# A change to a kernel

A Trainium2 kernel in raw Bass. Each change is traced through the code before it is run; then its result is given, and at the end why.

## The inputs

From the reference program:

~~~python
D_MODEL = 1024
BATCH = 1
SEQ = 512
DEPTH = 2
N_MIXERS = 2
PLE_DIM = 256
CONV_DIM = D_MODEL
CONV_WIDTH = 31
HEAD_DIM = 64
HEADS_PER_GROUP = 8
DILATION_GROUPS = ((128, 1), (512, 4), (2048, 16))
N_GROUPS = len(DILATION_GROUPS)
QKV_DIM = N_GROUPS * HEADS_PER_GROUP * HEAD_DIM
ATTN_OUT_DIM = HEADS_PER_GROUP * HEAD_DIM
BLOCK = 128
ROPE_THETA = 500000.0
ROT_DIM = HEAD_DIM // 4
EPS = 1e-6
NEG_INF = -1e30
N_CONV_LAYERS = (DEPTH + 1) // 2
N_ATTN_LAYERS = DEPTH // 2
OUT_SCALE = (2.0 * DEPTH) ** -0.5
PLE_SCALE = 0.5
DEPTH_2 = 1
CHUNK = 64
ATT_HEADS = 8
ATT_KV_HEADS = 2
ATT_HEAD_DIM = 64
IDX_HEADS = 8
IDX_HEAD_DIM = 64
TOPK_MAX = 256
Q_BLOCK = 128
MLSTM_HEADS = 4
MLSTM_QK_DIM = 64
MLSTM_V_DIM = 128
CONV_WIDTH_2 = 4
MIX_A = ATT_HEADS * ATT_HEAD_DIM
MIX_B = MLSTM_HEADS * MLSTM_V_DIM
D_FF = 2816
D_IN = sum(SPLIT_WIDTHS)
_drawn_inputs = setup_inputs
def setup_inputs(seed=0):
    out = dict(first_inputs(seed))
    for name, value in second_inputs(seed + 1).items():
        if name != "x":
            out[name + "_2"] = value
    return out
def setup_inputs(seed=0):
    import zlib
    import numpy as np
    out = dict(_drawn_inputs(seed))
    spreads = {}
    factors = {'norm_g': 7.191,
     'conv_dw_b': 5.406,
     'conv_ln_g': 8.0,
     'conv_ln_b': 8.0,
     'attn_q_norm': 8.0,
     'attn_k_norm': 8.0,
     'ple_norm_g': 33.731,
     'ffn1_norm_2': 5.276,
     'mix_norm_2': 3.849,
     'q_norm_2': 94.389,
     'k_norm_2': 92.637,
     'idx_k_norm_2': 112.232,
     'conv_b_2': 28.871,
     'b_i_2': 200.0,
     'b_f_2': 39.472,
     'm_head_norm_2': 64.0,
     'ffn2_norm_2': 23.702}
    for name, (base, spread) in spreads.items():
        noise = np.random.default_rng([zlib.crc32(name.encode()), seed]).standard_normal(out[name].shape)
        drawn = base * np.exp(spread * noise) if base else spread * noise
        out[name] = __import__('jax').numpy.asarray(drawn.astype(out[name].dtype))
    for name, factor in factors.items():
        out[name] = (out[name] * factor).astype(out[name].dtype)
    return out
~~~

## The kernel

This version passes the check below. Parts that the changes do not touch are left out, as marked.

~~~python
from collections import defaultdict
from contextlib import ExitStack, contextmanager
import numpy as np
import concourse.bass as bass
from concourse import mybir
P = 128
S = 512
D = 1024
KC = D // P
RING = 4
AHEAD = 3
EPS = 1e-6
NEG = -1e30
TAKEN = -3e38
CONV_W = 31
D_FF = 2816
FF = D_FF // P
HEAD = 64
GROUPS = 3
TOPK = 128
MH = 4
# ... lines 22 to 31 left out
for _name, _n in (("norm_g0", 8), ("norm_g1", 8), ("ple_g0", 8), ("ple_g1", 8), ("taps", 8 * 32), ("ln_g", 8),
                  ("ln_b", 8), ("q_norm", 1), ("k_norm", 1), ("ffn1", 8), ("mix", 8), ("q_norm2", 1),
                  ("k_norm2", 1), ("idx_norm", 1), ("q_pair", 1), ("k_pair", 1), ("turn", 1), ("conv2", 4 * 4), ("conv2_b", 4), ("m_head", 4), ("ffn2", 8),
                  ("b_i", 1), ("b_f", 1), ("inv_freq", 1), ("eps", 1), ("w_mq", 4 * 64), ("w_mk", 4 * 64)):
    PARAMS[_name] = _at
    _at += _n
# ... lines 38 to 44 stand in the diff
TILES = (32, 4, 8, 8, 40, 4, 8, 2 * FF, 24, 28, 16, 4, 8, 2 * FF, 24)
TILES0 = [sum(TILES[:n]) for n in range(15)]
READ0 = [4 + sum(READS[:n]) for n in range(15)]
LAST = 14
# ... lines 49 to 59 left out
class Counts:
    def __init__(self):
        self.n, self.rate, self.i = defaultdict(int), {}, None
    def at(self, sem, off=0):
        v = self.n.get(sem, 0) + off
        if self.i is not None and self.rate.get(sem, 0):
# ... lines 66 to 69 left out
    def up(self, sem, by=1):
        self.n[sem] = self.n.get(sem, 0) + by
        return self.at(sem)
    @contextmanager
    def repeat(self, eng, times, rates):
        before = dict(self.n)
# ... lines 76 to 80 left out
        made = {s: v - before.get(s, 0) for s, v in self.n.items() if v != before.get(s, 0)}
# ... lines 82 to 109 left out
def build(nc, weights, x_in, ple_in, pos_in, params_in, consts_in, masks_in, out, spill):
    ctx = ExitStack()
    with ctx:
        def sb(name, shape, dt=F32):
            return ctx.enter_context(nc.sbuf_tensor(name, shape, dt))
        def sem(name):
            return ctx.enter_context(nc.semaphore(name))
        sb("edge", [P, LINE - LINE // 4])
        X = sb("X", [P, KC, S])
# ... lines 119 to 121 left out
        H_hi, H_lo = scope(("H_hi", [P, KC, S], F32R), ("H_lo", [P, KC, S], F32R))
# ... lines 123 to 126 left out
        w_raw = sb("w_raw", [P, RING, D])
        w_hi = sb("w_hi", [P, RING, D], F32R)
        w_lo = sb("w_lo", [P, RING, D])
        par = sb("par", [P, PARAM_ROW])
        con = sb("con", [P, NCONST])
        sq = sb("sq", [P, 2, S])
        tmp = sb("tmp", [P, 2, S])
        var = sb("var", [P, S])
        r0 = sb("r0", [P, S])
        rs = sb("rs", [P, S])
        rx = sb("rx", [P, S])
        ps = ctx.enter_context(nc.psum_tensor("ps", [P, 8, S], F32))
        def const(name, n=P):
            return con[:, CONSTS[name]:CONSTS[name] + n]
        def col(name, j=0, n=1):
            return par[:, PARAMS[name] + j:PARAMS[name] + j + n]
        ident = const("ident")
        ones = const("ones")
        head_ones = const("head_ones")
        with ExitStack() as s_first:
# ... lines 147 to 149 left out
            with ExitStack() as s_conv:
                cv_Y, cv_G, pl_raw, pl_hi, pl_lo = [s_conv.enter_context(nc.sbuf_tensor(n, [P, m, S], dt)) for n, m, dt in (
                    ("cv_Y", KC, F32), ("cv_G", KC, F32), ("pl_raw", 4, F32), ("pl_hi", 4, F32R), ("pl_lo", 4, F32R))]
                cv_sg, cv_a, cv_yh, cv_yl, cv_acc = scope(
# ... lines 154 to 165 left out
        with ExitStack() as s_mix:
# ... lines 167 to 173 left out
            with ExitStack() as s_ml:
                ml_U, ml_k, ml_m, ml_h, ml_EB, ml_cT = [s_ml.enter_context(nc.sbuf_tensor(n, sh, F32)) for n, sh in (
# ... lines 176 to 182 left out
        landed = [sem(f"landed{i}") for i in range(RING)]
        x_loaded = [sem(f"x_loaded{q}") for q in range(4)]
        par_loaded, late_loaded, con_loaded, ple_loaded, mask_loaded, pos_loaded = (sem(n) for n in (
            "par_loaded", "late_loaded", "con_loaded", "ple_loaded", "mask_loaded", "pos_loaded"))
# ... lines 187 to 189 left out
        lo_landed = [sem(f"lo_landed{i}") for i in range(RING)]
        tile_done = sem("tile_done")
        read_out = sem("read_out")
        ended = {e: sem(f"ended_{e}") for e in ("act", "dve", "pe", "pool")}
# ... lines 194 to 199 stand in the diff
        x_squared = sem("x_squared")
        x_summed = sem("x_summed")
        x_totalled = sem("x_totalled")
        x_new = sem("x_new")
# ... lines 204 to 213 left out
        split_lo = sem("split_lo")
# ... lines 215 to 257 left out
                if v and s not in (tile_done, read_out, "prep", "tile") and s not in landed + lo_landed:
# ... lines 259 to 306 left out
        def attention_over(k, chunk=(), unit=(), step=()):
            for kind, sems in (("chunk", chunk), ("unit", unit), ("step", step)):
                for s in sems:
                    k.n[s] = k.n.get(s, 0) + TIMES[kind]
        def bank_of(tile):
            return tile % 4
        def value_rows(c, g):
            return at_SG[:, c % 2, :] if g == 1 else tmp[:, 1, :]
        def slot_bank(j):
            return 7 * (j % 2)
        def chunk(t, j):
            return t[:, bass.ds(j, 1), :]
        def flat(ap):
# ... lines 320 to 327 stand in the diff
            n_tiles = sum(TILES)
            with sp.Fori(1, n_tiles // RING) as i:
                for u in range(RING):
                    sp.wait_ge(lo_landed[u], 16 * i)
                    sp.dma_start(w_raw[:, u, :], weights[RING * i + u]).then_inc(landed[u], 16)
            for n in range(n_tiles // RING * RING, n_tiles + AHEAD):
                sp.wait_ge(lo_landed[n % RING], 16 * (n // RING))
                sp.dma_start(w_raw[:, n % RING, :], weights[n % N_TILES]).then_inc(landed[n % RING], 16)
            for m in range(KC):
                sp.wait_ge(read_out, READ0[LAST] + m + 1)
                sp.dma_start(out[:, m:m + 1, :], X[:, m:m + 1, :]).then_inc(stored, 16)
            sp.wait_ge(stored, 16 * KC)
        @block.gpsimd
        def _(pool):
            def low(n):
# ... lines 343 to 348 stand in the diff
            pool.wait_ge(dve_out, PAIR_CLEARED)
            for c in range(4):
                for j in range(SLOTS):
                    if j in QK_TILES:
# ... lines 353 to 358 left out
                        for h in range(2):
                            for to, of in ((0, 8), (8, 0)):
                                pool.dma_start(at_pair[h * HEAD + to:h * HEAD + to + 8, n % 2, :],
                                               raw[h * HEAD + of:h * HEAD + of + 8, :]).then_inc(pair_loaded[n % 2], 16)
# ... lines 363 to 366 left out
        def _(act):
            k = Counts()
            k.up(x_summed)
            def link(instr):
                instr.then_inc(act_chain, 1)
# ... lines 372 to 386 stand in the diff
                n = k.n.get(sq_done, 0)
                if n >= 2:
                    act.wait_ge(sq_used, k.at(sq_done, -1))
                act.activation(sq[:, n % 2, :], src, ACT.Square).then_inc(sq_done, 1)
                k.up(sq_done)
            def logs():
                act.preload_act_table_set("natural_log_exp_and_others")
            def guess(bank, scale, made=None, times=1):
                made = x_totalled if made is None else made
# ... lines 396 to 402 stand in the diff
                act.wait_ge(var_done, k.up(var_done))
                link(act.activation(r0[:, :], var[:, :], ACT.Ln))
                act.activation(r0[:, :], r0[:, :], ACT.Exp, scale=-0.5).then_inc(r0_done, 1)
                k.up(r0_done)
            def square_x(m, n=1):
                act.wait_ge(x_summed, k.at(x_summed))
                if k.n.get(r0_done, 0):
                    act.wait_ge(rs_done, k.at(r0_done))
                out_t = r0[:, :].rearrange("p (a s) -> p a s", a=1) if n == 1 else sq[:, 0:n, :]
                act.activation(out_t, X[:, m:m + n, :], ACT.Square).then_inc(x_squared, 1)
                k.up(x_squared)
                k.up(x_summed)
            def new_x(m, n, hi, gain, made):
                act.wait_ge(made, k.up(made))
                if hi is not None:
                    for j in range(m, m + n):
                        act.activation(hi[:, j, :], X[:, j, :], ACT.Copy, scale=col(gain, j)).then_inc(split_hi, 1)
                        k.up(split_hi)
                square_x(m, n)
            def split(dst, src_slot=None, src=None):
                act.wait_ge(tmp_done, k.up(tmp_done))
                copy(dst, tmp[:, src_slot, :] if src is None else src).then_inc(split_hi, 1)
# ... lines 425 to 430 left out
            def ple(hi, gain):
# ... lines 432 to 434 left out
                for u in range(KC):
                    k.up(tile_done)
                    act.wait_ge(read_out, k.up(read_out))
                    act.activation(sq[:, u % 2, :], tmp[:, u % 2, :], ACT.Sigmoid).then_inc(gated, 1)
# ... lines 439 to 442 left out
            def adds_to_x(parts, hi, gain, squared=True, between=None, keep=False):
                for u in range(KC):
                    for _ in range(parts):
                        prep()
                    if between is not None:
# ... lines 448 to 450 left out
                    if keep:
                        act.dma_start(spill[:, u:u + 1, :], X[:, u:u + 1, :]).then_inc(x_kept, 16)
            def ffn_up():
                logs()
                guess(4, 1.0 / D)
                with k.repeat(act, FF // 2, {scaled: 2, tmp_done: 2, gated: 2, split_hi: 2, **prep_rates(4)}) as i:
                    for j in range(2):
                        prep()
                        act.wait_ge(scaled, k.up(scaled))
                        act.activation(sq[:, j, :], sq[:, j, :], ACT.Silu).then_inc(gated, 1)
                        k.up(gated)
                        prep()
# ... lines 463 to 489 stand in the diff
            k.up(dve_out)
            def conv_gate(c):
                act.wait_ge(tile_done, CONV_DONE["s", c])
                act.activation(cv_sg[:, c % 2, :], ps[:, 2 * (c % 2) + 1, :], ACT.Sigmoid).then_inc(gated, 1)
                k.up(gated)
            conv_gate(0)
            for c in range(KC):
                prep()
                act.wait_ge(read_out, k.up(read_out))
                copy(cv_yh[:, c % 2, PAD:PAD + S], cv_a[:, c % 2, :]).then_inc(y_hi, 1)
# ... lines 500 to 502 left out
                for n, t in enumerate(DVE_TAPS[c][0:2]):
                    act.activation(cv_acc[:, n, t:S], cv_a[:, c % 2, 0:S - t], ACT.Copy if n else ACT.Identity,
                                   bias=0.0 if n else col("taps", 32 * c + CONV_W),
                                   scale=col("taps", 32 * c + CONV_W - 1 - t)).then_inc(taps_begun, 1)
# ... lines 507 to 511 left out
                act.wait_ge(tile_done, CONV_DONE["g", c])
# ... lines 513 to 520 left out
            def projected(t):
                act.wait_ge(tile_done, k.up(tile_done))
                for q in range(2):
# ... lines 524 to 526 left out
                    copy(dst, src).then_inc(read_out, 1)
# ... lines 528 to 722 left out
            for s_ in range(15):
# ... lines 724 to 745 left out
                if phase == 1 and h < MH:
                    act.wait_ge(diag_done, h + 1)
                    for b in range(NQ):
                        at = key_block(b)
                        last = act.activation(ml_E[:, at.start:at.start + P], ml_NMd[:, b, :], ACT.Exp,
                                              bias=ml_cT[:, b, h:h + 1])
                        if b < NQ - 1:
                            last = act.activation(ml_E[:, at.start + P:at.stop], ml_NM[:, P * (b + 1):S], ACT.Exp,
                                                  bias=ml_cT[:, b, h:h + 1])
# ... lines 755 to 778 left out
            for u in range(32):
# ... lines 780 to 793 left out
                if u - 1 in FILL and FILL[u - 1][0] != "pb":
                    kind, n = FILL[u - 1]
                    act.wait_ge(tile_done, TILES0[10] + FILL_NO[u - 1] + 1)
                    copy(mb[:, n, :] if kind == "gb" else gate_a(n), ps[:, FILL_NO[u - 1] % 2, :]).then_inc(read_out, 1)
# ... lines 798 to 808 left out
            act.dma_start(X[:, 0:4, :], spill[:, 0:4, :]).then_inc(x_back, 16)
# ... lines 810 to 815 left out
            for m in range(4):
                prep()
                act.wait_ge(tmp_done, k.up(tmp_done))
                copy(m_hi[:, 2 * m:2 * m + 2, :], mb[:, 2 * m:2 * m + 2, :]).then_inc(split_hi, 1)
                k.up(split_hi)
                if m == 1:
                    act.dma_start(X[:, 4:8, :], spill[:, 4:8, :]).then_inc(x_back, 16)
# ... lines 823 to 833 left out
        def _(dve):
            k = Counts()
            k.up(x_summed)
            def link(instr):
                instr.then_inc(dve_chain, 1)
                dve.wait_ge(dve_chain, k.up(dve_chain))
            def prep():
                k.up("prep")
            def prep_rates(tiles):
# ... lines 843 to 850 stand in the diff
                link(dve.scalar_tensor_tensor(to[:, :], to[:, :], -0.5, var[:, :], ALU.mult, ALU.mult))
                dve.scalar_tensor_tensor(to[:, :], to[:, :], 1.5, r0[:, :], ALU.add, ALU.mult).then_inc(rs_done, 1)
                dve.wait_ge(rs_done, k.up(rs_done))
            def head_var(bank):
                dve.wait_ge(sq_used, k.up(sq_used))
                dve.scalar_tensor_tensor(var[:, :], ps[:, bank, :], 1.0 / HEAD, ex[:, :], ALU.mult, ALU.add)\
# ... lines 857 to 861 left out
            def sum_x(n=1):
                dve.wait_ge(x_squared, k.up(x_squared))
                for j in range(n):
                    src = r0[:, :] if n == 1 else sq[:, j, :]
                    instr = dve.tensor_tensor(var[:, :], var[:, :], src, ALU.add)
# ... lines 867 to 870 left out
            def split_x(m, n, hi, lo, gain):
                if hi is not None:
                    for j in range(m, m + n):
                        dve.wait_ge(split_hi, k.up(split_hi))
                        dve.scalar_tensor_tensor(lo[:, j, :], X[:, j, :], col(gain, j), hi[:, j, :].bitcast(F32),
                                                 ALU.mult, ALU.subtract).then_inc(split_lo, 1)
                        k.up(split_lo)
                sum_x(n)
            def add_x(m, n, src, scale, made):
                dve.scalar_tensor_tensor(X[:, m:m + n, :], src, scale, X[:, m:m + n, :], ALU.mult, ALU.add)\
                    .then_inc(made, 1)
                dve.wait_ge(made, k.up(made))
            def split(dst, src, hi):
                dve.wait_ge(split_hi, k.up(split_hi))
                dve.tensor_tensor(dst, src, hi.bitcast(F32), ALU.subtract).then_inc(split_lo, 1)
                k.up(split_lo)
            def normed(gain, hi=H_hi, lo=H_lo, between=()):
                for c in range(KC + 1):
                    if c < KC:
                        if c >= 2:
                            dve.wait_ge(split_lo, k.at(split_lo))
# ... lines 892 to 907 left out
                    dve.tensor_tensor(tmp[:, v, :], ps[:, bank_of(k.n["prep"] - AHEAD - 1), :], rx[:, :], ALU.mult)\
# ... lines 909 to 916 left out
            def adds_to_x(parts, scale, hi, lo, gain, squared=True, between=None, moved=()):
# ... lines 918 to 926 left out
                for u in range(KC):
                    bank = bank_of(k.n["prep"] - AHEAD) if parts == 1 else u % 4
# ... lines 929 to 933 left out
                    dve.wait_ge(tile_done, k.up(tile_done, parts))
# ... lines 935 to 939 left out
            def ffn_up():
                newton(4, 1.0 / D, rx)
                with k.repeat(dve, FF // 2, {scaled: 2, read_out: 2, tmp_done: 2, gated: 2, split_hi: 2, split_lo: 2,
                                             tile_done: 4, **prep_rates(4)}) as i:
                    for j in range(2):
                        prep()
                        dve.wait_ge(tile_done, k.up(tile_done))
                        dve.tensor_tensor(sq[:, j, :], ps[:, bank_of(k.n["prep"] - AHEAD - 1), :], rx[:, :],
                                          ALU.mult).then_inc(scaled, 1)
                        k.up(scaled)
                        prep()
                        dve.wait_ge(tile_done, k.up(tile_done))
                        dve.tensor_tensor(tmp[:, j, :], ps[:, bank_of(k.n["prep"] - AHEAD - 1), :], rx[:, :],
# ... lines 953 to 955 left out
                        dve.tensor_tensor(tmp[:, j, :], sq[:, j, :], tmp[:, j, :], ALU.mult).then_inc(tmp_done, 1)
                        k.up(tmp_done)
                        split(chunk(mid_lo, 2 * i + j), tmp[:, j:j + 1, :], chunk(mid_hi, 2 * i + j))
# ... lines 959 to 962 left out
            def ple_low(n):
                m = slice(2 * n, 2 * n + 2)
                dve.tensor_tensor(pl_lo[:, m, :], pl_raw[:, m, :], pl_hi[:, m, :].bitcast(F32), ALU.subtract)\
                    .then_inc(dve_out, 1)
# ... lines 967 to 976 stand in the diff
            for c in range(KC):
                dve.wait_ge(gated, k.up(gated))
                a = cv_a[:, c % 2, :]
                dve.tensor_tensor(a, ps[:, 2 * (c % 2), :], cv_sg[:, c % 2, :], ALU.mult).then_inc(read_out, 1)
# ... lines 981 to 986 left out
                for n, t in enumerate(DVE_TAPS[c]):
# ... lines 988 to 990 left out
                    w = col("taps", 32 * c + CONV_W - 1 - t)
# ... lines 992 to 1004 left out
                dve.wait_ge(tile_done, CONV_DONE["d", c])
                dve.tensor_tensor(cv_Y[:, c, :], cv_acc[:, 0, :], ps[:, 5, :], ALU.add).then_inc(y_done, 1)
# ... lines 1007 to 1084 left out
            for c in range(5):
                a = c - 1
                for j in range(SLOTS):
                    if c < 4 and j - 1 in SUM_SLOT:
                        head_var(1)
                    if a >= 0 and 0 <= j <= UNITS:
# ... lines 1091 to 1094 left out
                        if u >= 0:
                            st, probs = at_st[:, u % 4, :], unit_home(a, u)
                            link(dve.tensor_tensor_reduce(
                                out=probs[:, S:S + 2 * P], in0=ps[:, far_bank(a, u), 0:2 * P], in1=at_far[:, :],
                                scale=HEAD ** -0.5, scalar=TAKEN, op0=ALU.add, op1=ALU.max, accum_out=st[:, 3:4]))
# ... lines 1100 to 1205 left out
                link(dve.tensor_tensor(acc[:, b * P:(b + 1) * P], acc[:, b * P:(b + 1) * P], const("diag_block"), ALU.add))
# ... lines 1207 to 1363 left out
            for m in range(4):
# ... lines 1365 to 1370 left out
                dve.tensor_tensor(y, y, g, ALU.add).then_inc(tmp_done, 1)
                dve.wait_ge(tmp_done, k.up(tmp_done))
                split(m_lo[:, 2 * m:2 * m + 2, :], y, m_hi[:, 2 * m:2 * m + 2, :])
                dve.wait_ge(split_lo, k.at(split_lo))
# ... lines 1375 to 1386 left out
        def _(pe):
            k = Counts()
            k.up(x_summed)
            def tile(groups, arriving=None, room=None, between=None):
                s = k.n.get("tile", 0) % RING
                k.up("tile")
                pe.wait_ge(lo_landed[s], k.up(lo_landed[s], 16))
                for bank, first, last, blocks in groups:
                    if room is not None and bank in room:
                        pe.wait_ge(read_out, room[bank])
                    for n, (b, x_hi, x_lo) in enumerate(blocks):
                        if between is not None:
                            between(n)
                        if arriving is not None:
                            pe.wait_ge(split_lo, arriving[n])
                        wh = w_hi[:, s, b * P:(b + 1) * P]
                        wl = w_lo[:, s, b * P:(b + 1) * P].bitcast(F32R)
                        for q, (w, x) in enumerate(((wh, x_hi), (wh, x_lo), (wl, x_hi))):
                            mm = pe.matmul(ps[:, bank, :], w, x, start=first and n == 0 and q == 0,
                                           stop=last and n == len(blocks) - 1 and q == 2,
                                           skip_group_check=between is not None)
                mm.then_inc(tile_done, 1)
            def two_tiles(banks, hi, lo, arriving, order, first_done=None):
                slots = [(k.n["tile"] + n) % RING for n in range(2)]
                k.up("tile", 2)
                ready = [k.up(lo_landed[s], 16) for s in slots]
                for which, b in order:
                    if b == 0:
                        pe.wait_ge(lo_landed[slots[which]], ready[which])
                    pe.wait_ge(split_lo, arriving[b])
                    wh = w_hi[:, slots[which], b * P:(b + 1) * P]
                    wl = w_lo[:, slots[which], b * P:(b + 1) * P].bitcast(F32R)
                    for q, (w, x) in enumerate(((wh, hi), (wh, lo), (wl, hi))):
                        mm = pe.matmul(ps[:, banks[which], :], w, x[:, b, :], start=b == 0 and q == 0,
                                       stop=b == KC - 1 and q == 2, skip_group_check=True)
                    if b == KC - 1:
# ... lines 1423 to 1428 stand in the diff
                first, second = [(0, b) for b in range(KC)], [(1, b) for b in range(KC)]
                return first[:KC - late] + second[:filling] + first[KC - late:] + second[filling:]
            def arrivals(per=1):
                return [k.n[split_lo] - KC // per + 1 + n // per for n in range(KC)]
            def blocks(hi, lo, n=KC, at=0, first=0):
                return [(first + b, hi[:, at + b, :], lo[:, at + b, :]) for b in range(n)]
            def single(hi, lo, arriving=None, least=0, between=None):
                pe.wait_ge(read_out, max(least, k.at(read_out, -3)))
                tile([(bank_of(k.n["tile"]), True, True, blocks(hi, lo))], arriving, between=between)
                k.up(read_out)
            def pair(hi, lo, arriving=None):
                pe.wait_ge(read_out, k.at(read_out, -1))
                for n in range(2):
                    tile([(bank_of(k.n["tile"]), True, True, blocks(hi, lo))], None if n else arriving)
                k.up(read_out)
            def sum_squares(c, n, bank=4, lhsT=None):
                pe.wait_ge(sq_done, k.up(sq_done))
                pe.matmul(ps[:, bank, :], ones if lhsT is None else lhsT, sq[:, (k.n[sq_done] - 1) % 2, :],
                          start=c == 0, stop=c == n - 1).then_inc(sq_used, 1)
                k.up(sq_used)
            def norm(bank=4):
                pe.wait_ge(x_summed, k.at(x_summed))
                pe.matmul(ps[:, bank, :], ones, var[:, :], start=True, stop=True).then_inc(x_totalled, 1)
# ... lines 1452 to 1465 left out
            def down(first, last_pair):
                for m in range(KC):
                    pe.wait_ge(read_out, max(first if m // 2 % 2 == last_pair // 2 else first - 1, k.at(read_out, -3)))
                    for part in range(3):
                        n = min(KC, FF - KC * part)
                        made = [k.n[split_lo] - FF + 1 + KC * part + b for b in range(n)]
                        tile([(m % 4, part == 0, part == 2, blocks(mid_hi, mid_lo, n=n, at=KC * part))],
                             None if m else made)
                    k.up(read_out)
            def up():
                for u in range(2):
                    pe.wait_ge(read_out, k.at(read_out, -1))
                    tile([(bank_of(k.n["tile"]), True, True, blocks(H_hi, H_lo))], None if u else arrivals())
                    if u == 0:
                        norm()
                    tile([(bank_of(k.n["tile"]), True, True, blocks(H_hi, H_lo))])
                    k.up(read_out)
                with k.repeat(pe, FF // 2 - 1, {"tile": 4, read_out: 2, **{lo: 16 for lo in lo_landed}}):
                    for u in range(2):
# ... lines 1485 to 1502 stand in the diff
                    if c:
                        pe.wait_ge(read_out, READ0[0] + c)
                    tile([(a, True, True, blocks(H_hi, H_lo))])
                    tile([(a + 1, True, True, blocks(H_hi, H_lo))])
                if c:
                    pe.wait_ge(gate_out, c)
                tile([(4, True, True, blocks(H_hi, H_lo))])
                if c:
                    pe.wait_ge(y_done, c)
                    pe.matmul(ps[:, 6, :], ones, cv_Y[:, c - 1, :], start=c == 1, stop=False, skip_group_check=True)
# ... lines 1513 to 1528 left out
            pe.matmul(ps[:, 6, :], ones, cv_Y[:, KC - 1, :], start=False, stop=True,
                      skip_group_check=True).then_inc(pe_out, 1)
# ... lines 1531 to 1561 left out
            def step_scores(a, v):
                near, far = (v + 1 if v + 1 < UNITS else None), (v if v >= 0 else None)
                q = 6 * (a % 2)
                if near is not None:
# ... lines 1566 to 1572 left out
                    mm = pe.matmul(ps[:, near_bank(a, near), :], at_raw[rows, q, r:S:4], at_raw[rows, q + 1, :],
                                   start=True, stop=True)
                if far is not None:
# ... lines 1576 to 1583 left out
                    for g in (1, 2):
                        mm = pe.matmul(ps[:, far_bank(a, far), (g - 1) * P:g * P], at_raw[rows, q + 2 * g, r:S:4],
                                       at_raw[rows, q + 2 * g + 1, r:S:4], start=True, stop=True)
                mm.then_inc(s_done, 1)
            def two_values(a, first):
# ... lines 1589 to 1594 left out
                for b in (4, 5, 0, 1, 2, 3):
                    for u in (first, first + 1):
# ... lines 1597 to 1599 left out
                        mm = pe.matmul(ps[rows, 6, r * P + q0:r * P + q1],
                                       at_V[:, 3 * (a % 2) + g, v * P + rows.start:v * P + rows.stop],
                                       at_PT[:, u % 2, BAND_AT[b]:BAND_AT[b] + q1 - q0], start=b == 4, stop=b == 3,
                                       skip_group_check=True)
                        if b == 3:
                            mm.then_inc(o_done, 1)
            def turn_probs(a, u):
# ... lines 1607 to 1610 left out
                for b in range(6):
                    mm = pe.transpose(ps[:, 4 + b // 4, (b % 4) * P:(b % 4 + 1) * P], probs[:, b * P:(b + 1) * P], ident)
# ... lines 1613 to 1699 left out
            def turn_values(h, bank):
# ... lines 1701 to 1703 left out
                for b in range(NQ):
                    mm = pe.transpose(ps[:, bank, b * P:(b + 1) * P], ml_U[:, 4 + h, b * P:(b + 1) * P], ident)
                mm.then_inc(v_turned, 1)
            def index_pairs(b):
                def pair(n):
# ... lines 1709 to 1716 left out
                    for h in (n - 1, n):
                        rows = slice(HEAD * (h % 2), HEAD * (h % 2) + HEAD)
                        pe.matmul(ps[:, 6 + h % 2, 0:P * (b + 1)], ds_U[rows, 4 + h // 2, b * P:(b + 1) * P],
                                  ds_kvi[rows, 1, 0:P * (b + 1)], start=True, stop=True,
                                  skip_group_check=True).then_inc(pe_out, 1)
                        k.up(pe_out)
                return pair
            for t in range(13):
# ... lines 1725 to 1736 left out
                if t == 2:
                    pe.wait_ge(read_out, k.at(read_out, -2))
                    for b in range(NQ):
                        mm = pe.transpose(ps[:, 4, b * P:(b + 1) * P], ml_sm[:, b * P:(b + 1) * P], ident)
                    mm.then_inc(small_turned, 1)
# ... lines 1742 to 1756 left out
                if t == 9:
                    pe.wait_ge(rs_done, k.at(rs_done))
                    pe.wait_ge(gates_done, 1)
                    for b in range(NQ):
                        mm = pe.transpose(ps[:, 4, 4 * b:4 * b + 4], ml_g[:, 0, b * P:(b + 1) * P], ident[0:4, 0:4])
                    mm.then_inc(small_turned, 1)
# ... lines 1763 to 1775 left out
            for s_ in range(15):
# ... lines 1777 to 1786 left out
                if phase == 0 and h < MH:
                    if h == 0:
                        pe.wait_ge(small_copied, 2)
                        pe.wait_ge(v_copied, V0 + 2)
                    else:
# ... lines 1792 to 1798 stand in the diff
                    pe.wait_ge(max_copied, h + 1)
                    pe.wait_ge(qk_copied, MH)
                    for b in range(NQ):
                        mm = pe.matmul(flat(ps[:, 4:7, :])[:, key_block(b)], ml_k[:, h, b * P:(b + 1) * P],
                                       ml_U[0:HEAD, h, b * P:S], start=True, stop=True)
                    mm.then_inc(kq_made, 1)
                if phase == 2 and h < MH:
                    if h:
                        pe.wait_ge(h_done, h)
                    for b in range(NQ):
                        pe.wait_ge(kq_done, NQ * h + b + 1)
                        for bank, w in ((2, ml_U[:, 4 + h, b * P:(b + 1) * P]), (3, ones)):
                            mm = pe.matmul(ps[:, bank, P * b:S], w, ml_E[:, key_block(b)], start=b == 0,
                                           stop=b == NQ - 1, skip_group_check=True)
                    mm.then_inc(sums_made, 1)
                if s_ == 9:
                    pe.wait_ge(var_done, k.at(var_done))
                    pe.wait_ge(read_out, k.at(read_out, -1))
                    for b in range(NQ):
                        mm = pe.transpose(ps[:, 7, b * P:(b + 1) * P], ds_kvi[:, 2, b * P:(b + 1) * P], ident)
                    mm.then_inc(v_turned, 1)
                if s_ in HEAD_SUMS:
                    if s_ > min(HEAD_SUMS):
                        pe.wait_ge(var_done, k.at(var_done))
                    if s_ == 2:
                        pe.wait_ge(v_copied, V0 + MH)
                    if s_ == 10:
                        pe.wait_ge(v_copied, V0 + MH + 1)
# ... lines 1827 to 1834 left out
            def fill(u):
                kind, n = FILL[u]
                if kind == "pb":
                    pe.wait_ge(read_out, k.at(read_out))
                    pe.wait_ge(split_lo, values)
# ... lines 1840 to 1846 left out
            for u in range(33):
                if u < 32:
                    b = SPARSE_UNITS[u][2]
                    pe.wait_ge(p_done, k.up(p_done))
                    for kb in range(b + 1):
                        mm = pe.transpose(ps[:, 6 + u % 2, kb * P:(kb + 1) * P],
# ... lines 1853 to 1859 left out
                if u:
# ... lines 1861 to 1865 left out
                    for kb in range(b + 1):
                        mm = pe.matmul(ps[rows, 2 + b % 2, c * P:(c + 1) * P],
# ... lines 1868 to 1923 left out
def _arrays(x, p, positions, norm_g, conv_w_in, conv_dw, conv_dw_b, conv_ln_g, conv_ln_b, conv_w_out, attn_w_in,
# ... lines 1925 to 1930 left out
    at = [0]
# ... lines 1932 to 1936 left out
        return np.stack([_tiles(a), _tiles(b)], axis=1).reshape(-1, P, a.shape[0])
# ... lines 1938 to 1964 left out
    put(np.stack([t[n] for c in range(4) for n in [s + c for s in (0, 12, 24, 4, 16, 8, 20, 28, 32, 36)]]))
# ... lines 1966 to 1970 left out
        w, np.cumsum([512, 128, 128, 512, 64, 8, 512, 512, 4, 4, 512, D]), axis=1)
# ... lines 1972 to 2013 left out
    inv = (1.0 / (f(500000.0) ** (np.arange(0, 16, 2, dtype=f) / f(16)))).astype(f)
    freq = np.zeros(HEAD, f)
    freq[0:16] = np.tile(inv, 2)
    param("inv_freq", np.tile(freq, 2)[:, None])
    param("eps", np.full((P, 1), EPS, f))
    param("w_mq", w_mq_2[0].transpose(1, 0, 2).reshape(P, -1))
# ... lines 2020 to 2026 stand in the diff
    res = np.arange(4)[None, :, None]
    key = np.arange(S)[None, None, :]
    dist = 4 * lq + res - key
# ... lines 2030 to 2032 left out
    masks = np.where(np.concatenate([near, same, same & ((lq - lk) % 4 == 0)], axis=2), f(0), f(NEG)).astype(f)
# ... lines 2034 to 2040 left out
~~~

## The check

Each version is built for the chip and then run in the instruction-level simulator with its race detector on. The run must end, and the outputs must be finite and agree with the reference within bounds. A version can fail by a data race, a semaphore race, a deadlock, NaN or inf, wrong values, a read of memory that it has not written, or a refusal by the build. The simulator fills memory that was never written with NaN and refuses most reads of bytes that still belong to an earlier tile.

## Change 1, to the kernel above

~~~diff
--- before.py
+++ after.py
@@ -38,7 +38,7 @@
 NPARAM = _at
 LINE = 128
 PARAM_ROW = -(-NPARAM // LINE) * LINE
-CONSTS = {"ident": 0, "ones": 128, "head_ones": 256, "diag_block": 384, "diag_causal": 512}
+CONSTS = {"ones": 0, "ident": 128, "head_ones": 256, "diag_block": 384, "diag_causal": 512}
 NCONST = 640
 N_TILES = 32 + 4 + 8 + 8 + 40 + 4 + 8 + (2 * FF + 24) + 40 + 8 + 8 + (2 * FF + 24)
 READS = (8, 8, 8, 8, 40, 4, 8, FF, 8, 28, 16, 4, 8, FF, 8)
@@ -194,6 +194,12 @@
         act_chain = sem("act_chain")
         dve_chain = sem("dve_chain")
         gated = sem("gated")
+        first_hi = sem("first_hi")
+        ones_loaded = sem("ones_loaded")
+        first_squared = sem("first_squared")
+        first_summed = sem("first_summed")
+        first_totalled = sem("first_totalled")
+        ln_done = sem("ln_done")
         sq_done = sem("sq_done")
         sq_used = sem("sq_used")
         r0_done = sem("r0_done")
@@ -320,8 +326,11 @@
             return ap.rearrange("p a b -> p (a b)")
         @block.sync
         def _(sp):
+            for q in (2, 3):
+                sp.dma_start(X[:, 2 * q:2 * q + 2, :], x_in[:, 2 * q:2 * q + 2, :]).then_inc(x_loaded[q], 16)
             for u in range(RING):
                 sp.dma_start(w_raw[:, u, :], weights[u]).then_inc(landed[u], 16)
+            sp.wait_ge(lo_landed[1], 16)
             for q in range(2):
                 sp.dma_start(pl_raw[:, 2 * q:2 * q + 2, :], ple_in[q]).then_inc(ple_loaded, 16)
             sp.dma_start(par[:, PARAMS["w_mq"]:NPARAM], params_in[:, PARAMS["w_mq"]:NPARAM]).then_inc(late_loaded, 16)
@@ -343,6 +352,8 @@
                 u = n % RING
                 pool.wait_ge(hi_done, n + 1)
                 pool.dma_start(w_lo[:, u, :], w_raw[:, u, :], accum_op=ALU.add).then_inc(lo_landed[u], 16)
+            pool.dma_start(ones, consts_in[:, CONSTS["ones"]:CONSTS["ones"] + P]).then_inc(ones_loaded, 16)
+            pool.dma_start(con[:, P:NCONST], consts_in[:, P:NCONST]).then_inc(con_loaded, 16)
             first = TILES0[4] + AHEAD + 1
             for n in range(first):
                 low(n)
@@ -372,15 +383,20 @@
                 act.wait_ge(act_chain, k.up(act_chain))
             def copy(out_ap, in_ap):
                 return act.activation(out_ap, in_ap, ACT.Copy)
-            def prep():
+            def prep_hi():
                 n = k.n.get("prep", 0)
                 s = n % RING
                 act.wait_ge(landed[s], k.up(landed[s], 16))
                 if n >= RING:
                     act.wait_ge(tile_done, k.at("prep", 1 - RING))
-                copy(w_hi[:, s, :], w_raw[:, s, :])
+                return copy(w_hi[:, s, :], w_raw[:, s, :])
+            def prep_low():
+                s = k.n.get("prep", 0) % RING
                 act.activation(w_lo[:, s, :].bitcast(F32R), w_raw[:, s, :], ACT.Copy, scale=-1.0).then_inc(hi_done, 1)
                 k.up("prep")
+            def prep():
+                prep_hi()
+                prep_low()
             def prep_rates(tiles, **more):
                 return {"prep": tiles, **{landed[s]: 4 * tiles for s in range(RING)}}
             def square(src):
@@ -396,7 +412,8 @@
                 act.wait_ge(made, k.up(made, times))
                 if k.n.get(r0_done, 0):
                     act.wait_ge(rs_done, k.at(r0_done))
-                link(act.activation(r0[:, :], ps[:, bank, :], ACT.Ln, bias=col("eps"), scale=scale))
+                act.activation(r0[:, :], ps[:, bank, :], ACT.Ln, bias=col("eps"), scale=scale).then_inc(ln_done, 1)
+                act.wait_ge(ln_done, k.up(ln_done))
                 act.activation(r0[:, :], r0[:, :], ACT.Exp, scale=-0.5).then_inc(r0_done, 1)
                 k.up(r0_done)
             def guess_var():
@@ -463,27 +480,28 @@
                         act.wait_ge(tmp_done, k.up(tmp_done))
                         copy(chunk(mid_hi, 2 * i + j), tmp[:, j:j + 1, :]).then_inc(split_hi, 1)
                         k.up(split_hi)
+            for q in (0, 1):
+                act.dma_start(X[:, 2 * q:2 * q + 2, :], x_in[:, 2 * q:2 * q + 2, :]).then_inc(x_loaded[q], 16)
             act.dma_start(par[:, 0:PARAMS["w_mq"]], params_in[:, 0:PARAMS["w_mq"]]).then_inc(par_loaded, 16)
-            act.dma_start(con[:, :], consts_in).then_inc(con_loaded, 16)
-            for q in range(4):
-                act.dma_start(X[:, 2 * q:2 * q + 2, :], x_in[:, 2 * q:2 * q + 2, :]).then_inc(x_loaded[q], 16)
             begin(k, 0)
-            prep()
-            for q in range(4):
-                act.wait_ge(x_loaded[q], 16)
-                if q >= 2:
-                    act.wait_ge(sq_used, q - 1)
-                act.activation((sq, tmp)[q % 2][:, :, :], X[:, 2 * q:2 * q + 2, :], ACT.Square).then_inc(sq_done, 1)
-                k.up(sq_done)
-                if q == 1:
-                    prep()
             logs()
+            act.wait_ge(x_loaded[2], 16)
+            act.activation(sq[:, :, :], X[:, 4:6, :], ACT.Square).then_inc(first_squared, 1)
+            act.wait_ge(x_loaded[3], 16)
+            for j in range(2):
+                act.activation(tmp[:, j, :], X[:, 6 + j, :], ACT.Square).then_inc(first_squared, 1)
+            prep_hi().then_inc(first_hi, 1)
             act.wait_ge(par_loaded, 16)
-            guess(7, 1.0 / D, sq_used, 4)
+            guess(7, 1.0 / D, first_totalled)
+            prep_low()
+            prep_hi().then_inc(first_hi, 1)
+            prep_low()
             for c in range(KC):
                 split(H_hi[:, c, :], c % 2)
-            prep()
-            prep()
+                if c in (1, 4):
+                    prep_hi()
+                if c in (2, 5):
+                    prep_low()
             act.wait_ge(ple_loaded, 32)
             copy(pl_hi[:, :, :], pl_raw[:, :, :]).then_inc(act_out, 1)
             k.up(act_out)
@@ -843,8 +861,9 @@
                 return {"prep": tiles}
             def newton(bank, scale, to, made=None, times=1):
                 k.up(x_totalled if made is None else made, times)
+                dve.wait_ge(ln_done, k.up(ln_done))
+                link(dve.tensor_scalar(var[:, :], ps[:, bank, :], scale, EPS, ALU.mult, ALU.add))
                 dve.wait_ge(r0_done, k.up(r0_done))
-                link(dve.tensor_scalar(var[:, :], ps[:, bank, :], scale, EPS, ALU.mult, ALU.add))
                 refine(to)
             def refine(to):
                 link(dve.tensor_tensor(to[:, :], r0[:, :], r0[:, :], ALU.mult))
@@ -967,10 +986,15 @@
                 k.up(dve_out)
             for y in (cv_yh, cv_yl):
                 dve.memset(y[:, :, 0:PAD].bitcast(F32), 0.0)
+            for q, t in ((0, cv_a), (1, cv_acc)):
+                dve.wait_ge(x_loaded[q], 16)
+                x = X[:, 2 * q:2 * q + 2, :]
+                link(dve.tensor_tensor(t[:, :, :], x, x, ALU.mult))
+                dve.tensor_tensor(t[:, 0, :], t[:, 0, :], t[:, 1, :], ALU.add).then_inc(first_summed, 1)
             prep()
             prep()
             dve.wait_ge(par_loaded, 16)
-            newton(7, 1.0 / D, rx, sq_used, 4)
+            newton(7, 1.0 / D, rx, first_totalled)
             normed("norm_g0")
             prep()
             prep()
@@ -1423,6 +1447,27 @@
                         mm.then_inc(tile_done, 1)
                         if which == 0 and first_done is not None:
                             first_done()
+            def first_tiles(arriving, late):
+                k.up("tile", 2)
+                for s in range(2):
+                    k.up(lo_landed[s], 16)
+                for n in range(KC + late):
+                    for s in range(2):
+                        if n < KC:
+                            if n == 0:
+                                pe.wait_ge(first_hi, s + 1)
+                            pe.wait_ge(split_lo, arriving[n])
+                            for x in (H_hi, H_lo):
+                                pe.matmul(ps[:, s, :], w_hi[:, s, n * P:(n + 1) * P], x[:, n, :],
+                                          start=n == 0 and x is H_hi, stop=False, skip_group_check=True)
+                        if n >= late:
+                            if n == late:
+                                pe.wait_ge(lo_landed[s], 16)
+                            b = n - late
+                            mm = pe.matmul(ps[:, s, :], w_lo[:, s, b * P:(b + 1) * P].bitcast(F32R), H_hi[:, b, :],
+                                           start=False, stop=b == KC - 1, skip_group_check=True)
+                            if b == KC - 1:
+                                mm.then_inc(tile_done, 1)
             def by_turns():
                 return [(which, b) for b in range(KC) for which in range(2)]
             def held_back(late, filling):
@@ -1485,18 +1530,24 @@
                         pair(H_hi, H_lo)
                 k.up(split_lo, FF)
             begin(k, 0)
+            pe.wait_ge(ones_loaded, 16)
+            pe.wait_ge(first_squared, 1)
+            for j in range(2):
+                pe.matmul(ps[:, 7, :], ones, sq[:, j, :], start=j == 0, stop=False)
+            pe.wait_ge(first_summed, 1)
+            pe.matmul(ps[:, 7, :], ones, cv_a[:, 0, :], start=False, stop=False)
+            for j in range(2):
+                pe.wait_ge(first_squared, 2 + j)
+                pe.matmul(ps[:, 7, :], ones, tmp[:, j, :], start=False, stop=False)
+            pe.wait_ge(first_summed, 2)
+            pe.matmul(ps[:, 7, :], ones, cv_acc[:, 0, :], start=False, stop=True).then_inc(first_totalled, 1)
             pe.wait_ge(con_loaded, 16)
-            for q in range(4):
-                pe.wait_ge(sq_done, k.up(sq_done))
-                for j in range(2):
-                    mm = pe.matmul(ps[:, 7, :], ones, (sq, tmp)[q % 2][:, j, :], start=q + j == 0, stop=q + j == 4)
-                mm.then_inc(sq_used, 1)
-                k.up(sq_used)
+            k.up(first_totalled)
             k.up(r0_done)
             k.up(rs_done)
             k.up(split_lo, KC)
             k.up(act_out)
-            two_tiles((0, 1), H_hi, H_lo, arrivals(), by_turns())
+            first_tiles(arrivals(), 3)
             for c in range(KC):
                 if c + 1 < KC:
                     a = 2 * ((c + 1) % 2)
@@ -1792,7 +1843,7 @@
                         pe.wait_ge(kq_done, NQ * h)
                     for n in range(2):
                         mm = pe.matmul(ps[:, 5 - n, :],
-                                       con[32 * n:32 * n + MH, 32 * n + h:32 * n + h + 1].to_broadcast([MH, P]),
+                                       ident[32 * n:32 * n + MH, 32 * n + h:32 * n + h + 1].to_broadcast([MH, P]),
                                        ml_m[32 * n:32 * n + MH, :], start=True, stop=True)
                     mm.then_inc(max_made, 1)
                 if phase == 1 and h < MH:
@@ -2020,7 +2071,7 @@
     param("w_mk", w_mk_2[0].transpose(1, 0, 2).reshape(P, -1))
     r, c = np.arange(P)[:, None], np.arange(P)[None, :]
     consts = np.concatenate(
-        [np.eye(P, dtype=f), np.ones((P, P), f), (r // HEAD == c // HEAD).astype(f),
+        [np.ones((P, P), f), np.eye(P, dtype=f), (r // HEAD == c // HEAD).astype(f),
          np.where((r < 64) & (c >= 64), f(NEG), f(0)), np.where(c < r, f(NEG), f(0))],
         axis=1).astype(f)
     lq = np.arange(P)[:, None, None]
~~~

### Trace

1. The hunks in order.
- `CONSTS` swaps "ones" and "ident"; the last hunk swaps the host arrays.
- Six semaphores are added: `first_hi`, `ones_loaded`, `first_squared`, `first_summed`, `first_totalled`, `ln_done`.
- SP loads X chunks 4..7 and the four weight slots, then waits `lo_landed[1]` before `pl_raw` and the late parameters.
- Pool loads `con` in two DMAs.
- ACT: `prep` is divided into `prep_hi` and `prep_low`; `guess` uses `ln_done` in place of `act_chain`; the opening is rewritten.
- DVE: `newton` reads PSUM after `ln_done`; squares of X 0..3 go to `cv_a` and `cv_acc`.
- PE: `first_tiles` (banks 0, 1) and a new bank 7 sum.
- The broadcast operand moves from `con` to `ident`.

2. Constants. The host order is now ones, eye, head_ones, diag_block, diag_causal, at offsets 0, 128, 256, 384, 512. `ones` is `con[:, 0:128]`, the second DMA covers 128..640, and the two are disjoint and complete. For n=1, h=2, `ident[32:36, 34:35]` selects row 34, the same one-hot column as before, now in `con` columns 128 onward. `ident[0:4, 0:4]` already shows that slicing the AP is a known form. Any hard-coded `con` index in left-out lines is unseen.

3. Who waits for the constants? PE does `wait_ge(ones_loaded, 16)` before its first use of `ones`, and `wait_ge(con_loaded, 16)` before `first_tiles`. DVE's `diag_block` read comes much later, behind PE tiles. Pool's two DMAs sit outside `low`, ahead of `low(0)`, and need no wait.

4. Does the new SP wait close a cycle? `lo_landed[1]` needs `low(1)`, which needs `hi_done` 2, so ACT's second `prep_low`. Before it ACT needs `x_loaded[2]` and `[3]` (issued first on SP), `landed[0]` and `landed[1]` (issued before the SP wait), `par_loaded` (ACT's own queue) and `first_totalled`. PE makes the last from `ones_loaded`, `first_squared` and `first_summed`. DVE's `first_summed` needs only `x_loaded[0]` and `[1]`, issued by ACT before any ACT wait. None needs `ple_loaded` or the late parameters. ACT's `wait_ge(ple_loaded, 32)` comes after both `prep_low` calls. There is no cycle here.

5. The sum of squares. `sq` holds X4, X5; `cv_a[0]` holds X0²+X1²; `tmp` holds X6², X7²; `cv_acc[0]` holds X2²+X3². All eight chunks enter bank 7 once. Start is set only at j=0 of `sq`, stop only on the last. `first_squared` goes 1 (both `sq` slots), 2 (`tmp[0]`), 3 (`tmp[1]`); PE waits 1, 2, 3. On DVE the multiply goes through `link`, which waits for its completion before the add reads `t[:, 1, :]`. That wait matters: the Trainium skill (VectorE: DVE Perf Modes) says the DRAIN alone does not make a same-engine read-after-write safe.

6. Are `cv_a` and `cv_acc` fit for this? Uses `cv_a[:, c % 2, :]` and `cv_acc[:, n, t:S]` with n in 0, 1 fit a middle size of 2. The declaration is left out, so size and dtype are not visible; the printed arithmetic treats both as ordinary scratch. They are allocated in one call with `cv_yh`, inside the `s_conv` block, so the two memsets and the `pl_raw` DMA are apart from them.

7. Reuse of the scratch. DVE writes `tmp` in `normed` after `newton`, which waits `ln_done` 1; the Ln waited `first_totalled` 1, on the last bank 7 matmul. Matmuls complete in program order, so all reads of `sq`, `tmp`, `cv_a` and `cv_acc` are over. The later conv writes to `cv_a` and `cv_acc` lie behind the same chain. X chunks 4..7, which DVE reads without its own wait, are covered because ACT waited `x_loaded[2]` and `[3]` before producing `ln_done` and `r0_done`.

8. `guess` against `newton`. Ln increments `ln_done`, ACT waits for it, then Exp in place on `r0`. DVE waits the same value, then reads the bank, so ACT and DVE do not read bank 7 or 4 together; that is the collision the PSUM page of the Trainium skill warns of. `var` is now written before `r0_done`. PE's `norm` read `var`, but `x_totalled` precedes Ln. ACT's reader of `var` is `guess_var`, whose Ln precedes its own `r0_done`. `refine` reads `r0` after `wait_ge(r0_done)`, and `link` covers `var`. The next `guess` waits `rs_done`, so `ln_done` cannot run ahead. Both sides count once per printed call; `guess_var` touches neither. In `ffn_up` the call is outside the repeat, so the rate table is unaffected. The pairing in left-out calls is unseen.

9. Lost counts. The old opening raised `sq_done` and `sq_used` by 4 on ACT and PE, and `sq_used` by 4 on DVE. All three are removed: DVE passes `first_totalled`, PE drops its ups, ACT drops its own. ACT's `square` now starts at n=0 in place of 4, the same parity, and PE reads slot `(k.n[sq_done] - 1) % 2`, which follows. The first two squares lose a wait on values the opening had met already. The reset or check around line 257 is left out; nothing printed shows how it treats the new names.

10. `prep` order. Preps 0 and 1 each run hi then low; at c=1 `prep_hi` takes n=2 and c=2 `prep_low` finishes it; c=4 and 5 do n=3. Only `prep_low` raises "prep", so both halves use the same slot. `landed` rises once per slot, `hi_done` reaches 4. Slots 2 and 3 were loaded before SP's wait, so ACT does not stall on them. DVE's four `prep` counts are unchanged.

11. `first_tiles(arrivals(), 3)`. `arriving` is 1..8. At n=0, PE waits `first_hi` 1 then 2, and `split_lo` 1; H_hi starts each bank. At n=3, `lo_landed[0]` and `[1]` at 16 are awaited and the w_lo block b=0 is used. At n=7, hi block 7 and lo block 4. At n=8..10, lo blocks 5, 6, 7, with stop at b=7. Each bank gets 8×3 products. `tile_done` rises twice in order 0, 1, as before. `first_hi` is attached to the copy that writes `w_hi`. ACT's next overwrite of slot 0 waits `tile_done`, and SP's refill of `w_raw` waits `lo_landed`, raised after Pool's read and after `hi_done`. Could the lo wait hang PE? `low(0)` and `low(1)` depend on ACT work before the splits, so it is met.

12. Weighing. Orders, counts and values close on the printed lines. The riskiest new access is the early use of `cv_a` and `cv_acc` as PE operands with later rewriting, closed by `guess(7, 1.0 / D, first_totalled)` with `dve.wait_ge(ln_done, ...)`. Remaining doubt lies in left-out bookkeeping and the shape of `cv_acc`. The forecast is that the version passes.

Verdict before the run: it passes the check (chance of passing: 83 in 100).

### Result

The version passed the check. It also gave the right result on a Trainium2 chip.

## Why change 1 passed

A near version failed with a semaphore race:

~~~text
SemaphoreRace: PE (I-6470) waits for semaphore $110 con_loaded >= 16, which can be met by Pool (I-128) (incremented it to 16) and also by Pool (I-129) (incremented it to 32): on hardware the wait may pass after either.
~~~

From that version to this one:

~~~diff
--- before.py
+++ after.py
@@ -196,7 +196,9 @@
         gated = sem("gated")
         first_hi = sem("first_hi")
+        ones_loaded = sem("ones_loaded")
         first_squared = sem("first_squared")
         first_summed = sem("first_summed")
         first_totalled = sem("first_totalled")
+        ln_done = sem("ln_done")
         sq_done = sem("sq_done")
         sq_used = sem("sq_used")
@@ -351,6 +353,6 @@
                 pool.wait_ge(hi_done, n + 1)
                 pool.dma_start(w_lo[:, u, :], w_raw[:, u, :], accum_op=ALU.add).then_inc(lo_landed[u], 16)
-            for at, n in ((CONSTS["ones"], P), (P, NCONST - P)):
-                pool.dma_start(con[:, at:at + n], consts_in[:, at:at + n]).then_inc(con_loaded, 16)
+            pool.dma_start(ones, consts_in[:, CONSTS["ones"]:CONSTS["ones"] + P]).then_inc(ones_loaded, 16)
+            pool.dma_start(con[:, P:NCONST], consts_in[:, P:NCONST]).then_inc(con_loaded, 16)
             first = TILES0[4] + AHEAD + 1
             for n in range(first):
@@ -411,5 +413,6 @@
                 if k.n.get(r0_done, 0):
                     act.wait_ge(rs_done, k.at(r0_done))
-                link(act.activation(r0[:, :], ps[:, bank, :], ACT.Ln, bias=col("eps"), scale=scale))
+                act.activation(r0[:, :], ps[:, bank, :], ACT.Ln, bias=col("eps"), scale=scale).then_inc(ln_done, 1)
+                act.wait_ge(ln_done, k.up(ln_done))
                 act.activation(r0[:, :], r0[:, :], ACT.Exp, scale=-0.5).then_inc(r0_done, 1)
                 k.up(r0_done)
@@ -858,6 +861,6 @@
                 return {"prep": tiles}
             def newton(bank, scale, to, made=None, times=1):
-                made = x_totalled if made is None else made
-                dve.wait_ge(made, k.up(made, times))
+                k.up(x_totalled if made is None else made, times)
+                dve.wait_ge(ln_done, k.up(ln_done))
                 link(dve.tensor_scalar(var[:, :], ps[:, bank, :], scale, EPS, ALU.mult, ALU.add))
                 dve.wait_ge(r0_done, k.up(r0_done))
@@ -1528,5 +1531,5 @@
                 k.up(split_lo, FF)
             begin(k, 0)
-            pe.wait_ge(con_loaded, 16)
+            pe.wait_ge(ones_loaded, 16)
             pe.wait_ge(first_squared, 1)
             for j in range(2):
@@ -1539,5 +1542,5 @@
             pe.wait_ge(first_summed, 2)
             pe.matmul(ps[:, 7, :], ones, cv_acc[:, 0, :], start=False, stop=True).then_inc(first_totalled, 1)
-            pe.wait_ge(con_loaded, 32)
+            pe.wait_ge(con_loaded, 16)
             k.up(first_totalled)
             k.up(r0_done)
~~~

The easiest place to break was the constants load, now split over two DMAs from Pool: `ones` first, the other 512 columns second. PE needs `ones` before the bank 7 sums, and it waits for the rest before `first_tiles`.

In the near version both DMAs incremented `con_loaded`, and PE waited for 16 and later 32. The message says the wait `con_loaded >= 16` can be met by Pool I-128 (incremented it to 16) or by Pool I-129 (incremented it to 32). So the wait for 16 did not prove that `ones` had landed. Issue order on Pool does not help: the Trainium skill (DMA: Bandwidth & Descriptors) says up to 16 SDMA engines finish independently, and that two DMAs in flight on one semaphore can fill each other's count.

The passing lines are `pool.dma_start(ones, ...).then_inc(ones_loaded, 16)` with `pe.wait_ge(ones_loaded, 16)`, and a second DMA that alone raises `con_loaded`, with `pe.wait_ge(con_loaded, 16)`. Each wait then has one producer and needs its full count. The diff also puts DVE's PSUM read in `newton` behind `ln_done`; the message does not concern those lines. The original kernel had one DMA for all of `con` on that semaphore, so the question did not arise. The rule comes from the message and the skill page. The near version on a chip was not run.

The trace in hindsight. The forecast was right. Step 3 bears on this point: it pairs `ones_loaded` and `con_loaded` with separate PE waits, and step 2 finds the column ranges disjoint. The trace never asks whether two Pool DMAs could meet one wait, so the property that protects the version is recorded but not argued.

Step 10 is false in "Slots 2 and 3 were loaded before SP's wait": their DMAs were only issued before it, and ACT's wait on `landed` establishes arrival. The pass is unaffected.

Step 2 left hard-coded `con` indices open, step 6 the shape of `cv_acc`, step 8 the pairing in left-out calls, step 9 the reset near the left-out check; the pass settles all four for this version.

To carry over. When one DMA is split into several whose pieces are awaited at different times, check that each partial wait has its own semaphore, or that the other pieces' increments are ordered after that wait or after the increments it counts, because otherwise the lower count on a shared one does not show which piece has landed.
